# A change to a kernel

A Trainium2 kernel in Tile for eight cores. Each change is traced through the code before it is run; then its result is given, and at the end why.

## The inputs

From the reference program:

~~~python
D_MODEL = 1024
BATCH = 1
SEQ = 512
DEPTH = 2
GRID_W = 64
CTX_LEN = 256
MIX_W = D_MODEL
N_MIXERS = 4
GROUP_W = MIX_W // N_MIXERS
HEAD_DIM = 64
A_HEADS = GROUP_W // HEAD_DIM
A_KV_HEADS = A_HEADS // 2
A_WINDOW = 128
A_BLOCK = 128
B_CHUNK = 128
B_GROUPS = 4
B_GROUP_W = GROUP_W // B_GROUPS
C_POOLS = (2, 4, 8, 16)
C_GROUP_W = GROUP_W // len(C_POOLS)
D_HEADS = GROUP_W // HEAD_DIM
D_WIN_ROWS = 8
D_WIN_COLS = 16
FF_DIM = ((8 * D_MODEL + 3 * 256 - 1) // (3 * 256)) * 256
ROPE_BASE = 10000.0
NORM_EPS = 1e-6
NEG_INF = -1e30
IN_WIDTHS = (A_HEADS * HEAD_DIM, A_KV_HEADS * HEAD_DIM, A_KV_HEADS * HEAD_DIM,
             GROUP_W, GROUP_W,
             GROUP_W,
             D_HEADS * HEAD_DIM, D_HEADS * HEAD_DIM, D_HEADS * HEAD_DIM)
IN_TOTAL = sum(IN_WIDTHS)
kernel_name = "hymba_style_hybrid_dit_block"
_drawn_inputs = setup_float32
def setup_float32(seed: int = 0) -> dict:
    key = jax.random.key(0)
    ks = jax.random.split(key, 24)
    f32 = jnp.float32
    def nrm(k, shape, s):
        return jax.random.normal(k, shape, f32) * s
    D, L = D_MODEL, DEPTH
    return {
        "x": nrm(ks[0], (BATCH, SEQ, D), 1.0),
        "c": nrm(ks[1], (BATCH, D), 1.0),
        "ctx": nrm(ks[2], (BATCH, CTX_LEN, D), 1.0),
        "c_ctx": nrm(ks[3], (D,), 1.0),
        "w_mod": nrm(ks[4], (L, D, 6 * D), 0.5 * D ** -0.5),
        "b_mod": nrm(ks[5], (L, 6 * D), 0.02),
        "g_mix": 1.0 + nrm(ks[6], (L, D), 0.05),
        "g_ffn": 1.0 + nrm(ks[7], (L, D), 0.05),
        "w_in": nrm(ks[8], (L, D, IN_TOTAL), D ** -0.5),
        "w_out": nrm(ks[9], (L, MIX_W, D), MIX_W ** -0.5),
        "a_q_gain": 1.0 + nrm(ks[10], (L, HEAD_DIM), 0.05),
        "a_k_gain": 1.0 + nrm(ks[11], (L, HEAD_DIM), 0.05),
        "a_sink": nrm(ks[12], (L, A_HEADS), 0.5),
        "b_v_gain": 1.0 + nrm(ks[13], (L, GROUP_W), 0.05),
        "b_w_s": nrm(ks[14], (L, B_GROUPS, B_CHUNK, B_CHUNK), B_CHUNK ** -0.5),
        "b_b_s": 1.0 + nrm(ks[15], (L, B_GROUPS, B_CHUNK), 0.02),
        "c_w_pool": nrm(ks[16], (L, len(C_POOLS), C_GROUP_W, C_GROUP_W), C_GROUP_W ** -0.5),
        "c_scale": 1.0 + nrm(ks[17], (L, GROUP_W), 0.1),
        "d_q_gain": 1.0 + nrm(ks[18], (L, HEAD_DIM), 0.05),
        "d_k_gain": 1.0 + nrm(ks[19], (L, HEAD_DIM), 0.05),
        "d_rpb": nrm(ks[20], (L, D_HEADS, 2 * D_WIN_ROWS - 1, 2 * D_WIN_COLS - 1), 0.1),
        "w_gate": nrm(ks[21], (L, D, FF_DIM), D ** -0.5),
        "w_up": nrm(ks[22], (L, D, FF_DIM), D ** -0.5),
        "w_down": nrm(ks[23], (L, FF_DIM, D), FF_DIM ** -0.5),
    }
def setup_float32(seed=0):
    import zlib
    import numpy as np
    out = dict(_drawn_inputs(seed))
    spreads = {}
    factors = {'ctx': 2.943,
     'g_mix': 3.296,
     'g_ffn': 2.693,
     'a_q_gain': 8.0,
     'a_k_gain': 8.0,
     'a_sink': 8.0,
     'b_v_gain': 7.296,
     'b_b_s': 8.0,
     'c_scale': 3.061,
     'd_q_gain': 8.0,
     'd_k_gain': 8.0,
     'd_rpb': 39.765}
    for name, (base, spread) in spreads.items():
        noise = np.random.default_rng([zlib.crc32(name.encode()), seed]).standard_normal(out[name].shape)
        drawn = base * np.exp(spread * noise) if base else spread * noise
        out[name] = __import__('jax').numpy.asarray(drawn.astype(out[name].dtype))
    for name, factor in factors.items():
        out[name] = (out[name] * factor).astype(out[name].dtype)
    return out
def setup_inputs():
    return {k: jnp.asarray(v).astype(jnp.bfloat16) for k, v in setup_float32(0).items()}
~~~

## The kernel

This version passes the check below. Parts that the changes do not touch are left out, as marked.

~~~python
import numpy as np
import concourse.bass as bass
from concourse import mybir
BF = mybir.dt.bfloat16
F32 = mybir.dt.float32
AF = mybir.ActivationFunctionType
OP = mybir.AluOpType
AXL = mybir.AxisListType
AX = ("core_a", "core_b", "hbm")
GRP = [list(range(8))]
NEG = -1e30
def input_shard_spec():
# ... lines 13 to 25 left out
def _tables():
# ... lines 27 to 63 left out
    t["msk"] = _bf(np.concatenate([mul[:, fl], add[:, fl]], axis=2))
# ... lines 65 to 76 left out
    pc = np.zeros((8, 128, 8), np.float32)
    for r in range(8):
        if r < 4:
            pc[r, :, r] = 1.0
            pc[r, :, 5] = 1.0
        else:
            pc[r, :, 4] = NEG
            pc[r, :, 6] = 1.0
    t["pc"] = pc
    return t
def kernel(tc, ins, outs):
    nc = tc.nc
    T = {k: nc.inline_tensor(v, name="tab_" + k) for k, v in _tables().items()}
    from contextlib import ExitStack
    with ExitStack() as es:
        W = es.enter_context(tc.sbuf_pool(name="W", bufs=1))
        A = es.enter_context(tc.sbuf_pool(name="A", bufs=1))
# ... lines 94 to 97 left out
        dram = es.enter_context(tc.tile_pool(name="dram", bufs=1, space=bass.MemoryType.DRAM))
        def big():
            return PB.tile([128, 1024], F32, name="S")
        def sp(dt=F32):
            return PP.tile([128, 512 if dt == F32 else 1024], dt, name="pt")
        def sc(dt=F32):
            return PC.tile([128, 512 if dt == F32 else 1024], dt, name="bc")
        def exch(pairs, mode, stream=None, after=()):
            with ExitStack() as st:
                for t in after:
                    st.enter_context(tc.issue_after(t.ins))
# ... lines 109 to 115 left out
        gate = [None]
        def ld(out, in_, eng=None):
            d = (eng or nc.sync).dma_start(out=out, in_=in_)
            if gate[0] is not None:
                tc.add_manual_dep(d.ins, gate[0].ins.name, SYNC, reason="bulk load behind the exchange")
            return d
        pidS = nc.sync.partition_id()
        pidT = nc.tensor.partition_id()
        pidG = nc.gpsimd.partition_id()
        typ = pidS // 4
        c2 = W.tile([128, 2], BF, name="c2")
        nc.sync.dma_start(out=c2[:, 0:1], in_=ins["c"].rearrange("o d -> d o"))
        nc.scalar.dma_start(out=c2[:, 1:2], in_=ins["c_ctx"][:].rearrange("(d o) -> d o", o=1))
        wm0 = W.tile([128, 6144], BF, name="wm0", tag="wm")
        nc.sync.dma_start(out=wm0[:, 0:2048], in_=ins["w_mod"][0, :, 0:2048])
        cst = W.tile([128, 896], BF, name="cst")
        nc.scalar.dma_start(out=cst[:], in_=T["cst"][:, :])
# ... lines 133 to 135 left out
        nc.scalar.dma_start(out=xsh[0:64, :], in_=ins["x"][0])
        nc.scalar.dma_start(out=xsh[64:96, :], in_=ins["ctx"][0])
        vecr = W.tile([128, 128], BF, name="vecr")
        cs2 = W.tile([128, 2, 512], F32, name="cs2")
        cosT, sinT = cs2[:, 0, :], cs2[:, 1, :]
        pct = W.tile([128, 8], F32, name="pct")
        band = W.tile([128, 4, 96], BF, name="band")
        msk = W.tile([128, 2, 896], BF, name="msk")
        mulT, addT = msk[:, 0, :], msk[:, 1, :]
        vec2r = W.tile([16, 128], BF, name="vec2r")
        wqkv = [W.tile([128, 8, 192], BF, name=f"wqkv{l}") for l in range(2)]
        wbc = {}
# ... lines 148 to 156 left out
        rT = [W.tile([128, 896], BF, name=f"rT{l}") for l in range(2)]
        skr = W.tile([128, 2, 4], BF, name="skr")
        qoff = pidS * 64 + typ * 1024
        koff = typ * (pidS * 64 + 1280) + (1 - typ) * ((pidS // 2) * 64 + 256)
        voff = typ * (pidS * 64 + 1536) + (1 - typ) * ((pidS // 2) * 64 + 384)
        qoff, koff, voff = [nc.sync.snap(nc.s_assert_within(v, 0, 1984)) for v in (qoff, koff, voff)]
        def load_qkv(l):
            wi = ins["w_in"][l].rearrange("(k p) f -> p k f", p=128)
            ld(wqkv[l][:, :, 0:64], wi[:, :, bass.ds(qoff, 64)])
            ld(wqkv[l][:, :, 64:128], wi[:, :, bass.ds(koff, 64)])
# ... lines 167 to 173 stand in the diff
            nc.vector.memset(rp[:], 0.0)
            nc.gpsimd.dma_start(out=rp[:, :, 48:79], in_=ins["d_rpb"][:, bass.ds(pidG % 4, 1)].rearrange("l h a b -> (h a) l b"))
            nc.gpsimd.dma_start(out=scr[:].rearrange("(l a b) -> a l b", l=2, a=16)[0:15], in_=rp[:])
        def load_rT(l, eng):
            for r2 in range(2):
                o = l * 2048 + (1 - r2) * 128
                src = scr[o:o + 1]
                src = bass.AP(tensor=src.tensor, offset=src.offset, ap=[[1, 64], [128, 14], [1, 64]])
                ld(rT[l][r2 * 64:(r2 + 1) * 64, :].rearrange("p (m c) -> p m c", c=64), src, eng)
        def load_small(l):
            ws = ins["b_w_s"][l]
            ld(wsr[l][0:64], ws[:, bass.ds((pidS % 2) * 64, 64), :].rearrange("g p q -> p g q"))
            ld(wsr[l][64:96], ws[:, bass.ds((pidS % 4) * 32, 32), :].rearrange("g p q -> p g q"))
            ld(bsr[l][:, 0:64], ins["b_b_s"][l][:, bass.ds((pidS % 2) * 64, 64)])
            ld(bsr[l][:, 64:96], ins["b_b_s"][l][:, bass.ds((pidS % 4) * 32, 32)])
            nc.gpsimd.memset(wpool[l][:], 0.0)
            for g2 in range(2):
                ld(wpool[l][g2 * 64:(g2 + 1) * 64, :, g2 * 64:(g2 + 1) * 64],
                   ins["c_w_pool"][l].rearrange("(a b) c d -> b c a d", b=2)[g2])
        def load_out(l):
            wo[l] = W.tile([128, 8, 1024], BF, name=f"wo{l}", tag="wo")
            w = ins["w_out"][l]
            ld(wo[l][:, 4:8, :], w[256:768, :].rearrange("(k p) n -> p k n", p=128))
            for half, base in ((0, 0), (1, 768)):
                v = w[base:base + 256, :].rearrange("(R j p) n -> j R p n", R=4, j=4)
                for j in range(4):
                    ld(wo[l][half * 64:(half + 1) * 64, j, :], v[j])
        def load_gu(l):
            ld(wg[l][:], ins["w_gate"][l].rearrange("(k p) f -> p k f", p=128))
            ld(wu[l][:], ins["w_up"][l].rearrange("(k p) f -> p k f", p=128))
# ... lines 204 to 224 stand in the diff
        nc.vector.memset(one1[:], 1.0)
        epst = W.tile([128, 1], F32, name="epst")
        nc.vector.memset(epst[:], 1e-6)
        act = nc.scalar.activation
        V = nc.vector
        mm = nc.tensor.matmul
        def lnexp():
            return nc.scalar.preload_act_table_set("natural_log_exp_and_others")
        HS = [slice(0, 4), slice(4, 8)]
        last = [None]
# ... lines 235 to 238 left out
        def modulation(l, wm, s0, s1):
            return mod_send(l, mod_mm(wm, s0, s1), s0, s1)
        def mod_mm(wm, s0, s1):
            n = (s1 - s0) * 8
            ps = sc()
# ... lines 244 to 247 left out
        def mod_send(l, ps, s0, s1):
# ... lines 249 to 252 left out
            return mg, send([(mg[:], mp[:], "R p f -> S p R f")], "repeat", stream="m")
        def mod_finish(l, mg, s0, s1):
            n = (s1 - s0) * 8
            md = mod[l][:, s0:s1].rearrange("p s k v -> p (s k v)")
            V.tensor_reduce(md, mg[:].rearrange("p r f -> p f r"), AXL.X, OP.add)
            mv = mod[l][:, s0:s1].rearrange("p s k v -> p (s k) v")
            b = vec[:, l * 48 + s0 * 8:l * 48 + s1 * 8].unsqueeze(2).to_broadcast([128, n, 2])
            V.tensor_add(mv, mv, b)
            for s, gb in ((1, 96), (4, 112)):
                if s0 <= s < s1:
                    v = mod[l][:, s]
                    g = vec[:, gb + l * 8:gb + l * 8 + 8].unsqueeze(2).to_broadcast([128, 8, 2])
                    V.scalar_tensor_tensor(v, v, 1.0, g, OP.add, OP.mult)
        def bc(l, s, v, n, h):
            return mod[l][:, s, 4 * h:4 * h + 4, v].unsqueeze(2).to_broadcast([128, 4, n])
        class Norm:
# ... lines 269 to 281 left out
            def sums(self):
                ps = sc() if self.n == 64 else sp()
                for k in range(8):
                    mm(ps[:, 0:self.n], ones, self.sq[:, k, :], start=k == 0, stop=k == 7)
                act(self.r[:], ps[:, 0:self.n], AF.Ln, bias=epst[:])
                act(self.r[:], self.r[:], AF.Exp, scale=-0.5)
# ... lines 288 to 292 left out
            def fin(self):
                n, v = self.n, self.v
                H = [A.tile([128, 4, 16 + 8 * n], BF, name=f"H{self.tag}{h}") for h in range(2)]
                prs = []
                for h, ks in enumerate(HS):
                    in1 = bc(self.l, self.s_sc, v, n, h) if self.early else self.rb()
                    V.tensor_tensor(self.a[:, ks], self.a[:, ks], in1, OP.mult)
                    V.tensor_tensor(self.hT[:, ks], self.a[:, ks], bc(self.l, self.s_sh, v, n, h), OP.add)
                    if self.pads:
                        nc.gpsimd.memset(H[h][:, :, 0:8], 0.0)
                        nc.gpsimd.memset(H[h][:, :, 8 + 8 * n:16 + 8 * n], 0.0)
                    prs.append((H[h][:, :, 8:8 + 8 * n], self.hT[:, ks, :], "R p k t -> S p k (R t)"))
                tr = send(prs, "repeat", stream="c" if v else None)
                return self.hT, H, tr
        vec2 = W.tile([128, 16], F32, name="vec2")
        def prep_gain(l, d):
            gq = W.tile([128, 1], F32, name=f"gq{l}")
            g2 = W.tile([128, 1], F32, name=f"g2{l}")
            V.tensor_mul(gq[:], vec2[:, 10 + l:11 + l], pct[:, 5:6])
            V.tensor_mul(g2[:], vec2[:, 12 + l:13 + l], pct[:, 6:7])
# ... lines 313 to 317 left out
        def prep_bias(l, d):
            skf = W.tile([128, 1], F32, name=f"skf{l}")
            sk = W.tile([128, 1], BF, name=f"sk{l}")
            t4 = W.tile([128, 4], F32, name=f"t4{l}")
            V.tensor_tensor(t4[:], skr[:, l, :], pct[:, 0:4], OP.mult)
            V.tensor_reduce(skf[:], t4[:], AXL.X, OP.add)
            V.tensor_add(sk[:], skf[:], pct[:, 4:5])
            TT = W.tile([128, 896], BF, name=f"TT{l}")
            V.tensor_tensor(TT[:], rT[l][:], mulT, OP.mult)
            V.tensor_tensor(TT[:], TT[:], addT, OP.add)
            d.update(TT=TT, sk=sk)
        def prep_bc(l, d):
            wsT = W.tile([128, 4, 96], BF, name=f"wsT{l}")
            tp = sc(BF)
            for g in range(4):
                nc.tensor.transpose(tp[:, g * 96:(g + 1) * 96], wsr[l][:, g, :], ident[0:96, 0:96])
            V.tensor_copy(wsT[:].rearrange("p g t -> p (g t)"), tp[:, 0:384])
            bsb = W.tile([128, 2, 96], F32, name=f"bsb{l}")
            ps = sc()
            for gp in range(2):
                mm(ps[:, gp * 96:(gp + 1) * 96], sel[:, gp, :], bsr[l][:], start=True, stop=True)
            V.tensor_copy(bsb[:].rearrange("p g t -> p (g t)"), ps[:, 0:192])
            d.update(wsT=wsT, bsb=bsb)
        class QK:
            def __init__(self, l, H, n, pr, tag):
                self.l, self.H, self.n, self.pr = l, H, n, pr
                self.ss = {}
                Tn = 8 * n
                self.ps = [big(), big()] if n == 64 else [sp()]
                self.sq = A.tile([128, Tn], BF, name=f"qsq{n}")
                self.sd = A.tile([128, Tn], F32, name=f"qsd{n}")
                self.q = A.tile([64, Tn], BF, name=f"qT{tag}")
                self.k = A.tile([64, Tn], BF, name=f"kT{tag}")
                if n == 64:
                    self.qn = A.tile([128, Tn], BF, name="qn")
                    self.t1 = A.tile([128, Tn], F32, name="t1")
            def p(self, i):
                return self.ps[i][:, 0:256]
            def proj(self, i):
                for k in range(8):
                    mm(self.p(i), wqkv[self.l][:, k, 0:128], self.H[k // 4][:, k % 4, 8 + 256 * i:264 + 256 * i], start=k == 0, stop=k == 7)
            def square(self, i):
                c = slice(256 * i, 256 * i + 256)
                act(self.sq[:, c], self.p(i), AF.Square)
                if self.n == 64:
                    nc.scalar.copy(self.qn[:, c], self.p(i))
                    V.scalar_tensor_tensor(self.t1[:, c], self.p(i), self.pr["gq"][:], cosT[:, c], OP.mult, OP.mult)
            def sums(self, i):
                c = slice(256 * i, 256 * i + 256)
                ss = self.ss[i] = sp() if self.n == 64 else self.ps[i]
                mm(ss[:, 256:512], oblk, self.sq[:, c], start=True, stop=True)
                if self.n == 64:
                    mm(ss[:, 0:256], self.pr["rg"][:], self.qn[:, c], start=True, stop=True)
                act(self.sd[:, c], ss[:, 256:512], AF.Ln, bias=epst[:])
                act(self.sd[:, c], self.sd[:, c], AF.Exp, scale=-0.5)
            def rope(self, i):
                c = slice(256 * i, 256 * i + 256)
                t2 = A2.tile([128, 256], F32, name="t2")
                V.tensor_tensor(t2[:], self.ss[i][:, 0:256], sinT[:, c], OP.mult)
                V.tensor_tensor(self.t1[:, c], self.t1[:, c], t2[:], OP.add)
            def fin(self, i):
                c = slice(256 * i, 256 * i + 256)
                if self.n == 64:
                    V.tensor_tensor(self.k[:, c], self.t1[64:128, c], self.sd[64:128, c], OP.mult)
                    V.tensor_tensor(self.q[:, c], self.t1[0:64, c], self.sd[0:64, c], OP.mult)
                else:
# ... lines 384 to 398 stand in the diff
                self.pr, self.q, self.kts, self.vts, self.TT, self.asrc, self.n = pr, q, kts, vts, TT, asrc, n
                self.nk = sum(w for _, w in kts)
                self.rbo = 896 if n == 64 else 384
                self.S_, self.st, self.P, self.pt, self.PT, self.D, self.rb = {}, {}, {}, {}, {}, {}, {}
            def S(self, i, js=None):
                if i not in self.S_:
                    self.S_[i] = big() if self.n == 64 else sc()
                S = self.S_[i]
                o = 0
                for j, (kT, w) in enumerate(self.kts):
                    if js is None or j in js:
                        hasb = self.TT is not None and j == 0
                        if hasb:
                            b0 = 384 - 128 * i
                            mm(S[:, o:o + w], flip, self.TT[:, b0:b0 + w], start=True, stop=False)
                        mm(S[:, o:o + w], self.q[:, i * 128:(i + 1) * 128], kT[:, 0:w], start=not hasb, stop=True)
                    o += w
                if js is None or len(self.kts) - 1 in js:
                    mm(S[:, o:o + 1], ident, self.pr["sk"][:], start=True, stop=True)
            def sm(self, i):
                S, nk = self.S_[i], self.nk
                st = self.st[i] = A2.tile([128, 4], F32, name="st")
                V.tensor_reduce(st[:, 0:1], S[:, 0:nk + 1], AXL.X, OP.max, negate=True)
                P = self.P[i] = A2.tile([128, nk + 1], BF, name=f"P{self.n}")
                act(P[:], S[:, 0:nk + 1], AF.Exp, bias=st[:, 0:1], accum_out=st[:, 1:2])
            def T(self, i):
                nk = self.nk
                nkt = nk // 128
                st, S = self.st[i], self.S_[i]
# ... lines 428 to 430 left out
                pt = sp(BF)
# ... lines 432 to 436 left out
                mm(S[0:64, self.rbo:self.rbo + 128], one1[:], D[:], start=True, stop=True)
# ... lines 438 to 440 left out
                nc.scalar.copy(rb[:], S[0:64, self.rbo:self.rbo + 128])
                nc.scalar.copy(PT[:, hk:nkt], pv[:, hk:nkt])
            def pv(self, i):
                nd = 128 // self.n
                ps = sp()
                for kt, (v, vi) in enumerate(self.vts):
                    mm(ps[0:64, 0:128], v[:, vi, :], self.PT[i][:, kt, :], start=kt == 0, stop=kt == len(self.vts) - 1)
                V.tensor_tensor(self.asrc[:, i * nd:(i + 1) * nd, :], ps[0:64, 0:128].rearrange("p (s t) -> p s t", s=nd),
                                self.rb[i][:].rearrange("p (s t) -> p s t", s=nd), OP.mult)
            def send(self, tag):
                att = A.tile([128, 4, self.n], BF, name=f"att{tag}", tag=f"att{self.n}")
                tr = send([(att[:], self.asrc[:], "R (j p) S t -> S (R p) j t")], "rearrange", stream="c" if self.n == 32 else None)
                return att, tr
        class Mix:
            def __init__(self, l, pr, streams):
                self.l, self.pr, self.streams = l, pr, streams
# ... lines 457 to 460 left out
                self.vps = sc()
                self.ups = sc()
                self.cps, self.cins = {}, {}
            def uv(self, j):
                l = self.l
                hT, H, n = self.streams[j]
                o = self.offs[j]
                dv = 2 if n == 64 else 4
                for k in range(8):
                    mm(self.vps[:, j * 256:j * 256 + 256], H[k // 4][:, k % 4, bass.ds((pidT // dv) * 128 + 8, 128)],
                       wbc[l][:, k, 256:512], start=k == 0, stop=k == 7)
                for m in range(2):
                    for k in range(8):
                        mm(self.ups[:, m * 96 + o:m * 96 + o + n], wbc[l][:, k, m * 128:(m + 1) * 128], hT[:, k, :], start=k == 0, stop=k == 7)
            def gelu(self):
                ns, Wd = len(self.streams), self.Wd
                act(self.gv[:, 0:ns], self.vps[:].rearrange("p (a b) -> p a b", a=2)[:, 0:ns], AF.Gelu_apprx_tanh)
                act(self.u[:, :, 0:Wd], self.ups[:, 0:192].rearrange("p (m t) -> p m t", m=2)[:, :, 0:Wd], AF.Gelu_apprx_tanh)
                lnexp()
            def c(self, j):
                hT, H, n = self.streams[j]
                w = n + 16
                cps = sc()
                for k in range(8):
                    mm(cps[0:w, 0:256], H[k // 4][:, k % 4, bass.ds(pidT * n, w)], wbc[self.l][:, k, 512:768], start=k == 0, stop=k == 7)
                self.cps[j] = cps
# ... lines 487 to 493 stand in the diff
                for j in range(len(self.streams)):
                    bs = A.tile([128, 6], F32, name=f"bst{j}")
                    V.bn_stats(bs[:], self.gv[:, j])
                    mv = A.tile([128, 4], F32, name=f"bmv{j}")
                    V.bn_aggr(mv[:, 0:2], bs[:])
                    act(mv[:, 2:3], mv[:, 1:2], AF.Ln, bias=epst[:])
                    act(mv[:, 3:4], mv[:, 2:3], AF.Exp, scale=-0.5)
                    mvs.append(mv)
                self.mvs = mvs
            def vhat(self):
                for j, mv in enumerate(self.mvs):
                    vh = A.tile([128, 256], BF, name=f"vh{j}")
                    V.tensor_scalar(vh[:], self.gv[:, j], mv[:, 0:1], mv[:, 3:4], OP.subtract, OP.mult)
                    self.vh.append(vh)
            def pool(self):
                l, Wd = self.l, self.Wd
                pps = sc()
                for j, ((hT, H, n), o) in enumerate(zip(self.streams, self.offs)):
                    cin = self.cins[j]
                    for g in range(4):
                        mm(pps[(g % 2) * 64:(g % 2) * 64 + 64, (g // 2) * 96 + o:(g // 2) * 96 + o + n],
                           cin[:, g * 64:(g + 1) * 64], band[0:n + 16, g, o:o + n], start=True, stop=True)
# ... lines 516 to 518 left out
            def z(self):
                l, Wd = self.l, self.Wd
                zps = sc()
                zv = zps[:, 0:192].rearrange("p (m t) -> p m t", m=2)
                for (hT, H, n), o, vh in zip(self.streams, self.offs, self.vh):
                    for g in range(4):
                        mm(zv[(g % 2) * 64:(g % 2) * 64 + 64, g // 2, o:o + n], vh[:, g * 64:(g + 1) * 64],
                           self.pr["wsT"][:, g, o:o + n], start=True, stop=True)
                ops_ = sc()
# ... lines 528 to 533 left out
                for gp in range(2):
                    V.scalar_tensor_tensor(zt[:, gp, 0:Wd], zv[:, gp, 0:Wd], vec2[:, 6 + 2 * l + gp:7 + 2 * l + gp],
                                           self.pr["bsb"][:, gp, 0:Wd], OP.mult, OP.add)
                V.tensor_tensor(mb[:, 0:2, 0:Wd], zt[:, :, 0:Wd], self.u[:, :, 0:Wd], OP.mult)
        class Out:
            def __init__(self, l, mb, o, xt, n, tag):
# ... lines 540 to 542 left out
                self.ps = [(big() if n == 64 else sc())[:, 0:4 * n].rearrange("p (d t) -> p d t", d=4) for _ in range(2)]
# ... lines 544 to 555 left out
                ks = HS[h]
                V.tensor_tensor(self.x1[:, ks], self.ps[h], bc(self.l, 2, self.v, self.n, h), OP.mult)
                V.tensor_tensor(self.x1[:, ks], self.x1[:, ks], self.xt[:, ks], OP.add)
        class FFN:
            def __init__(self, l, H, n, xt, chunks=None):
                self.l, self.H, self.n, self.xt = l, H, n, xt
                self.v = 0 if n == 64 else 1
                self.Tn = 8 * n
                self.av = A.tile([128, 3, self.Tn], BF, name=f"act{n}")
                self.x2 = A.tile([128, 8, n], F32, name="x2x" if n == 64 else "x2c")
                self.chunks = chunks or [[0, 1, 2, 3], [4, 5, 6, 7]]
# ... lines 567 to 578 stand in the diff
                    mm(self.ps[f][0:M, o:o + self.Tn], wt[:, k, f * 128:f * 128 + M], self.H[k // 4][:, k % 4, 8:8 + self.Tn], start=k == 0, stop=k == 7)
            def silu(self, f):
                M = 128 if f < 2 else 96
                ps, Tn = self.ps[f], self.Tn
                if self.n == 64:
                    s = A2.tile([128, Tn], BF, name="sg")
                    act(s[0:M], ps[0:M, 0:Tn], AF.Silu)
                    V.tensor_tensor(self.av[0:M, f, :], ps[0:M, Tn:2 * Tn], s[0:M], OP.mult)
                    return
                t = self.t[f] = A2.tile([128, Tn], F32, name="sgc")
                V.tensor_scalar(t[0:M], ps[0:M, 0:Tn], -1.0, 43.0, OP.mult, OP.min)
                act(t[0:M], t[0:M], AF.Exp)
                act(t[0:M], t[0:M], AF.Ln, bias=1.0)
                act(t[0:M], t[0:M], AF.Exp, scale=-1.0)
            def gate(self, f):
                M = 128 if f < 2 else 96
                ps, Tn, t = self.ps[f], self.Tn, self.t[f]
                V.tensor_tensor(t[0:M], ps[0:M, 0:Tn], t[0:M], OP.mult)
                V.tensor_tensor(self.av[0:M, f, :], ps[0:M, Tn:2 * Tn], t[0:M], OP.mult)
            def down(self, c, d):
                ch = self.chunks[c]
                if d == 0:
                    self.src = A.tile([128, 8, len(ch), self.n], BF, name=f"ds{self.n}{c}", tag=f"ds{self.n}{c}" if c < 2 else "ds320")
                dt = ch[d]
                ps = sp() if self.n == 64 or d % 2 else sc()
# ... lines 604 to 610 stand in the diff
                return send([(dst[:], self.src[:], "R p S d t -> S p R d t")], "rearrange",
                            stream="c" if self.n == 32 else (None, "b", "d")[c])
            def reduce(self, c):
                ch = self.chunks[c]
                n, x2, dc = self.n, self.x2, len(ch)
                ps = big()
                for r in range(8):
                    mm(ps[:, 0:dc * n], ident, self.dst[c][:, r].rearrange("p d t -> p (d t)"), start=r == 0, stop=r == 7)
                for o in range(0, dc, 4):
                    ks = slice(ch[o], ch[o] + min(4, dc))
                    m = ks.stop - ks.start
# ... lines 622 to 628 stand in the diff
        act(cs[:], c2[:], AF.Silu)
        lnexp()
        mg, trm = modulation(0, wm0, 0, 2)
        load_rT(0, nc.gpsimd)
        xT = A.tile([128, 8, 64], F32, name="xT0")
        xTc = A.tile([128, 8, 32], F32, name="xT0c")
        tp = sc(BF)
        for k in range(8):
            nc.tensor.transpose(tp[:, k * 96:(k + 1) * 96], xsh[:, k * 128:(k + 1) * 128], ident[0:96, 0:96])
        tv = tp[:, 0:768].rearrange("p (k t) -> p k t", k=8)
        V.tensor_copy(xT[:], tv[:, :, 0:64])
# ... lines 640 to 645 left out
            ncx.half(h)
        nx.sums()
        ncx.sums()
        tp = sc(BF)
        nc.tensor.transpose(tp[:, 0:128], vecr[:], ident)
        vec = W.tile([128, 128], F32, name="vec")
        V.tensor_copy(vec[:], tp[:, 0:128])
        nx.pre()
        ncx.pre()
        mod_finish(0, mg, 0, 2)
# ... lines 656 to 665 stand in the diff
        ld(band[:].rearrange("p a b -> p (a b)"), T["band"][bass.ds(pidS, 1)].rearrange("o p g f -> (o p) (g f)"))
        load_out(0)
        load_gu(0)
        load_rT(1, nc.sync)
        tp = sc(BF)
        nc.tensor.transpose(tp[:, 0:16], vec2r[:], ident[0:16, 0:16])
        V.tensor_copy(vec2[:], tp[:, 0:16])
        prs = [dict(), dict()]
# ... lines 674 to 694 stand in the diff
            at.T(0)
            at.T(1)
            f[1]()
            at.S(2)
            at.sm(2)
            at.pv(0)
            at.S(3)
            at.sm(3)
            at.pv(1)
            f[2]()
            at.T(2)
            at.T(3)
            f[3]()
# ... lines 708 to 743 stand in the diff
            ld(wm1[:, h * 2048:(h + 1) * 2048], ins["w_mod"][1, :, h * 2048:(h + 1) * 2048])
        gate[0] = tra
        load_dn(0)
        mx.pool()
        mx.z()
        atc.S(0)
        atc.S(1)
        ox = Out(0, mx.mb, 0, xT, 64, "x0")
        ox.mbpart()
        mod_finish(0, later[0], 2, 6)
        atc.sm(0)
        atc.sm(1)
        atc.T(0)
        atc.T(1)
# ... lines 758 to 765 left out
        nx.sums()
        mps = mod_mm(wm1, 0, 6)
        _, H2x, trx = nx.fin()
        mg1, _ = mod_send(1, mps, 0, 6)
        oc = Out(0, mx.mb, 64, xTc, 32, "c0")
        oc.mbpart()
        ncx = Norm(0, oc.x1, 32, 3, 4, "c")
        for h in range(2):
            oc.attpart(attc, h)
            ncx.half(h)
        ncx.sums()
        _, H2c, trc = ncx.fin()
        gate[0] = trc
        load_qkv(1)
        load_uv(1)
# ... lines 781 to 806 stand in the diff
        fx.reduce(0)
        nx.half(0)
        for d in range(4, 8):
            fc.down(0, d)
        fc.a2a(0)
# ... lines 812 to 817 stand in the diff
        load_out(1)
        load_gu(1)
        fc.reduce(0)
        ncx = Norm(1, fc.x2, 32, 0, 1, "c")
        ncx.half(0)
        ncx.half(1)
# ... lines 824 to 849 stand in the diff
        mx.pool()
        mx.z()
        ox = Out(1, mx.mb, 0, fx.x2, 64, "x1")
        ox.mbpart()
        nx = Norm(1, ox.x1, 64, 3, 4, "x")
        for h in range(2):
            ox.attpart(att, h)
            nx.half(h)
# ... lines 858 to 864 stand in the diff
            w = len(ch)
            xb = A2.tile([128, w, 64], BF, name="xb")
            V.tensor_copy(xb[:], fx.x2[:, ch[0]:ch[0] + w])
            tp = sc(BF)
            for k in range(w):
                nc.tensor.transpose(tp[0:64, k * 128:(k + 1) * 128], xb[:, k, :], ident)
            osrc = A2.tile([64, 128 * w], BF, name="osrc")
            V.tensor_copy(osrc[:], tp[0:64, 0:128 * w])
            og = W.tile([64, 8, 128 * w], BF, name=f"og{c}", tag=("wm", "wbc", "wo")[c])
            send([(og[:], osrc[:], "R p f -> S p R f")], "repeat", stream=("o", "p", "q")[c])
            nc.sync.dma_start(out=outs[0][0].rearrange("(r t) d -> t r d", r=8)[:, :, ch[0] * 128:(ch[0] + w) * 128], in_=og[:])
~~~

## The check

Each version is built for the chip and then run in the instruction-level simulator with its race detector on. The run must end, and the outputs must be finite and agree with the reference within bounds. A version can fail by a data race, a semaphore race, a deadlock, NaN or inf, wrong values, a read of memory that it has not written, or a refusal by the build. The simulator fills memory that was never written with NaN and refuses most reads of bytes that still belong to an earlier tile. Tile gives a tile its slot at its first write; tiles of one tag take their slots in the order in which the code first writes them, while other ready work may be reordered; a deadlock over slots is found when the kernel is built.

## Change 1, to the kernel above

~~~diff
--- before.py
+++ after.py
@@ -167,7 +167,8 @@
             ld(wqkv[l][:, :, 128:192], wi[:, :, bass.ds(voff, 64)])
         def load_uv(l):
             wbc[l] = W.tile([128, 8, 768], BF, name=f"wbc{l}", tag="wbc")
-            ld(wbc[l][:, :, 0:512], ins["w_in"][l].rearrange("(k p) f -> p k f", p=128)[:, :, 512:1024])
+            for h in (1, 0):
+                ld(wbc[l][:, :, 256 * h:256 * h + 256], ins["w_in"][l].rearrange("(k p) f -> p k f", p=128)[:, :, 512 + 256 * h:768 + 256 * h])
         def load_c(l):
             ld(wbc[l][:, :, 512:768], ins["w_in"][l].rearrange("(k p) f -> p k f", p=128)[:, :, 1024:1280])
         def load_rpb():
@@ -204,21 +205,11 @@
         def load_dn(l):
             ld(wd[l][:, 0:2, :], ins["w_down"][l][0:256].rearrange("(k p) f -> p k f", p=128))
             ld(wd[l][0:96, 2, :], ins["w_down"][l][256:352])
+        nc.vector.memset(vec2r[:], 0.0)
         load_rpb()
         ld(cs2[:].rearrange("p a b -> p (a b)"), T["cs"][bass.ds(typ, 1)].rearrange("o p f -> (o p) f"))
         ld(vecr[0:96, :], ins["b_mod"].rearrange("l (k p) -> (l k) p", p=128))
         ld(vecr[96:112, :], ins["g_mix"].rearrange("l (k p) -> (l k) p", p=128))
-        ld(vecr[112:128, :], ins["g_ffn"].rearrange("l (k p) -> (l k) p", p=128))
-        nc.vector.memset(vec2r[:], 0.0)
-        ld(vec2r[10:12, 0:64], ins["a_q_gain"][:, :])
-        ld(vec2r[10:12, 64:128], ins["a_k_gain"][:, :])
-        ld(vec2r[12:14, 0:64], ins["d_q_gain"][:, :])
-        ld(vec2r[12:14, 64:128], ins["d_k_gain"][:, :])
-        ld(vec2r[2:6, :], ins["c_scale"].rearrange("l (k p) -> (l k) p", p=128))
-        ld(vec2r[6:10, :], ins["b_v_gain"].rearrange("l (k p) -> (l k) p", p=128))
-        ld(pct[:], T["pc"][bass.ds(pidS, 1)].rearrange("o p f -> (o p) f"))
-        sk_ap = ins["a_sink"][:, :]
-        ld(skr[:], bass.AP(tensor=sk_ap.tensor, offset=sk_ap.offset, ap=[[0, 128], [4, 2], [1, 4]]))
         ENG = mybir.EngineType
         es.enter_context(tc.manual_schedule(engines={ENG.PE, ENG.Activation, ENG.DVE, ENG.SP}))
         one1 = W.tile([128, 64], BF, name="one1")
@@ -384,15 +375,15 @@
                     gq = self.pr["gq"]
                     V.scalar_tensor_tensor(self.k[:, c], self.p(i)[64:128], gq[64:128], self.sd[64:128, c], OP.mult, OP.mult)
                     V.scalar_tensor_tensor(self.q[:, c], self.p(i)[0:64], gq[0:64], self.sd[0:64, c], OP.mult, OP.mult)
-        def v_proj(l, H, n, tag, pool=None):
+        def v_proj(l, H, n, tag, on_act=False):
             nt = 8 * n // 128
-            ps = (pool or sp)()
+            ps = sp()
             for t in range(nt):
                 for k in range(8):
                     mm(ps[:, t * 64:(t + 1) * 64], H[k // 4][:, k % 4, 8 + 128 * t:136 + 128 * t],
                        wqkv[l][:, k, 128:192], start=k == 0, stop=k == 7)
             v = A.tile([128, nt, 64], BF, name=f"v{tag}")
-            V.tensor_copy(v[:].rearrange("p a b -> p (a b)"), ps[:, 0:nt * 64])
+            (nc.scalar.copy if on_act else V.tensor_copy)(v[:].rearrange("p a b -> p (a b)"), ps[:, 0:nt * 64])
             return v
         class Att:
             def __init__(self, pr, q, kts, vts, TT, asrc, n):
@@ -487,7 +478,7 @@
             def cin(self, j):
                 w = self.streams[j][2] + 16
                 cin = self.cins[j] = A.tile([w, 256], BF, name=f"cin{w - 16}")
-                V.tensor_copy(cin[:], self.cps[j][0:w, 0:256])
+                nc.scalar.copy(cin[:], self.cps[j][0:w, 0:256])
             def ln(self):
                 self.vh = []
                 mvs = []
@@ -567,12 +558,10 @@
                 self.dst = []
                 self.ps = {}
                 self.t = {}
-            def up(self, f, w, nwarm=0):
+            def up(self, f, w):
                 M = 128 if f < 2 else 96
                 if w == 0:
                     self.ps[f] = big() if self.n == 64 else (big() if f else sc())
-                    if nwarm:
-                        warm(self.ps[f], nwarm)
                 o = w * self.Tn
                 wt = (wg, wu)[w][self.l]
                 for k in range(8):
@@ -604,7 +593,7 @@
                 for f in range(3):
                     M = 128 if f < 2 else 96
                     mm(ps[:, 0:self.Tn], wd[self.l][0:M, f, dt * 128:(dt + 1) * 128], self.av[0:M, f, :], start=f == 0, stop=f == 2)
-                (V.tensor_copy if d % 2 else nc.scalar.copy)(self.src[:, :, d, :], ps[:, 0:self.Tn].rearrange("p (s t) -> p s t", s=8))
+                (nc.scalar.copy if d % 2 else V.tensor_copy)(self.src[:, :, d, :], ps[:, 0:self.Tn].rearrange("p (s t) -> p s t", s=8))
             def a2a(self, c):
                 dst = A.tile([128, 8, len(self.chunks[c]), self.n], BF, name=f"dd{self.n}{c}", tag=f"dd{self.n}{c}" if c < 2 else "dd320")
                 self.dst.append(dst)
@@ -622,7 +611,8 @@
                     g = mod[self.l][:, 5, ks, self.v].unsqueeze(2).to_broadcast([128, m, n])
                     V.tensor_tensor(x2[:, ks], ps[:, o * n:(o + m) * n].rearrange("p (d t) -> p d t", d=m), g, OP.mult)
                     V.tensor_tensor(x2[:, ks], x2[:, ks], self.xt[:, ks], OP.add)
-        def warm(ps, n):
+        def warm(n):
+            ps = sc()
             for _ in range(n):
                 mm(ps[:, 0:512], ident, cst[:, 0:512], start=True, stop=True)
         cs = W.tile([128, 2], BF, name="cs")
@@ -656,10 +646,21 @@
         hTx, Hx, trx = nx.fin()
         hTc, Hc, trc = ncx.fin()
         gate[0] = trm
+        ld(msk[:].rearrange("p a b -> p (a b)"), T["msk"][bass.ds(typ, 1)].rearrange("o p f -> (o p) f"))
         load_qkv(0)
+        ld(vecr[112:128, :], ins["g_ffn"].rearrange("l (k p) -> (l k) p", p=128))
+        ld(vec2r[10:12, 0:64], ins["a_q_gain"][:, :])
+        ld(vec2r[10:12, 64:128], ins["a_k_gain"][:, :])
+        ld(vec2r[12:14, 0:64], ins["d_q_gain"][:, :])
+        ld(vec2r[12:14, 64:128], ins["d_k_gain"][:, :])
+        ld(vec2r[2:6, :], ins["c_scale"].rearrange("l (k p) -> (l k) p", p=128))
+        ld(vec2r[6:10, :], ins["b_v_gain"].rearrange("l (k p) -> (l k) p", p=128))
+        ld(pct[:], T["pc"][bass.ds(pidS, 1)].rearrange("o p f -> (o p) f"))
+        sk_ap = ins["a_sink"][:, :]
+        ld(skr[:], bass.AP(tensor=sk_ap.tensor, offset=sk_ap.offset, ap=[[0, 128], [4, 2], [1, 4]]))
+        gate[0] = trx
+        load_uv(0)
         gate[0] = trc
-        load_uv(0)
-        ld(msk[:].rearrange("p a b -> p (a b)"), T["msk"][bass.ds(typ, 1)].rearrange("o p f -> (o p) f"))
         load_c(0)
         ld(wm0[:, 2048:6144], ins["w_mod"][0, :, 2048:6144])
         load_small(0)
@@ -674,21 +675,29 @@
         prep_gain(0, prs[0])
         prep_gain(1, prs[1])
         nop = lambda: None
-        def qkv_x(l, Hx, pr, nwarm):
+        def qkv_x(l, Hx, pr):
             qx = QK(l, Hx, 64, pr, "x")
-            warm(qx.ps[0], nwarm)
             for i in range(2):
                 qx.proj(i)
                 qx.square(i)
             for i in range(2):
                 qx.sums(i)
-            if l == 0:
-                prep_bias(0, pr)
             for i in range(2):
                 qx.rope(i)
                 qx.fin(i)
-            return qx
+            vx = v_proj(l, Hx, 64, "x")
+            return qx, vx
+        def kv_c(l, Hc, pr):
+            qc = QK(l, Hc, 32, pr, "c")
+            qc.proj(0)
+            qc.square(0)
+            qc.sums(0)
+            qc.fin(0)
+            vc = v_proj(l, Hc, 32, "c", True)
+            return qc, vc
         def attention(at, f):
+            at.S(0)
+            at.S(1)
             at.sm(0)
             at.sm(1)
             f[0]()
@@ -708,36 +717,29 @@
             at.pv(2)
             at.pv(3)
         pr = prs[0]
-        qx = qkv_x(0, Hx, pr, 10)
+        prep_bias(0, pr)
+        warm(10)
+        qx, vx = qkv_x(0, Hx, pr)
+        qc, vc = kv_c(0, Hc, pr)
         mx = Mix(0, pr, [(hTx, Hx, 64), (hTc, Hc, 32)])
         mx.uv(0)
-        qc = QK(0, Hc, 32, pr, "c")
-        qc.proj(0)
-        qc.square(0)
-        qc.sums(0)
-        qc.fin(0)
-        mx.uv(1)
-        mx.gelu()
         asrc = A.tile([64, 8, 64], BF, name="asrc")
         asrcc = A.tile([64, 8, 32], BF, name="asrcc")
-        at = Att(pr, qx.q, [(qx.k, 512), (qc.k, 256)], None, pr["TT"], asrc, 64)
-        for i in range(2):
-            at.S(i)
-        vx = v_proj(0, Hx, 64, "x")
-        vc = v_proj(0, Hc, 32, "c")
         vcl = [(vc, i) for i in range(2)]
-        at.vts = [(vx, i) for i in range(4)] + vcl
+        at = Att(pr, qx.q, [(qx.k, 512), (qc.k, 256)], [(vx, i) for i in range(4)] + vcl, pr["TT"], asrc, 64)
         atc = Att(pr, qc.q, [(qc.k, 256)], vcl, None, asrcc, 32)
         later = []
-        def f1():
-            later.append(modulation(0, wm0, 2, 6)[0])
         def f2():
+            mx.c(0)
             mx.c(1)
             mx.cin(0)
             mx.cin(1)
+            later.append(modulation(0, wm0, 2, 6)[0])
+            mx.ln()
+        def f3():
             prep_bc(0, pr)
-            mx.ln()
-        attention(at, [lambda: mx.c(0), f1, f2, mx.vhat])
+            mx.vhat()
+        attention(at, [lambda: mx.uv(1), mx.gelu, f2, f3])
         att, tra = at.send("x0")
         wm1 = W.tile([128, 6144], BF, name="wm1", tag="wm")
         for h in range(3):
@@ -781,26 +783,38 @@
         load_small(1)
         fx = FFN(0, H2x, 64, ox.x1)
         fc = FFN(0, H2c, 32, oc.x1, [list(range(8))])
-        def up_x(fx, nwarm):
+        def up_x(fx, mid=nop):
             for f in range(3):
                 for w in range(2):
-                    fx.up(f, w, nwarm if f + w == 0 else 0)
+                    fx.up(f, w)
                 fx.silu(f)
+                if f == 0:
+                    mid()
             lnexp()
         def down(F):
             for c, ch in enumerate(F.chunks):
                 for d in range(len(ch)):
                     F.down(c, d)
                 F.a2a(c)
-        up_x(fx, 3)
-        mod_finish(1, mg1, 0, 6)
         prep_bias(1, prs[1])
+        warm(3)
+        up_x(fx, lambda: mod_finish(1, mg1, 0, 6))
         for f in range(3):
             for w in range(2):
                 fc.up(f, w)
-            fc.silu(f)
-            fc.gate(f)
-        down(fx)
+            if f < 2:
+                fc.silu(f)
+                fc.gate(f)
+        fx.down(0, 0)
+        fc.silu(2)
+        fx.down(0, 1)
+        fc.gate(2)
+        fx.down(0, 2)
+        fx.down(0, 3)
+        fx.a2a(0)
+        for d in range(4):
+            fx.down(1, d)
+        fx.a2a(1)
         for d in range(4):
             fc.down(0, d)
         nx = Norm(1, fx.x2, 64, 0, 1, "x", True)
@@ -812,6 +826,7 @@
         fx.reduce(1)
         nx.half(1)
         nx.sums()
+        warm(2)
         hTx, Hx, trx = nx.fin()
         gate[0] = trx
         load_c(1)
@@ -824,26 +839,19 @@
         ncx.sums()
         hTc, Hc, trc = ncx.fin()
         pr = prs[1]
-        qx = qkv_x(1, Hx, pr, 4)
+        prep_bc(1, pr)
+        warm(2)
+        qx, vx = qkv_x(1, Hx, pr)
+        qc, vc = kv_c(1, Hc, pr)
         mx = Mix(1, pr, [(hTx, Hx, 64)])
         mx.uv(0)
-        qc = QK(1, Hc, 32, pr, "c")
-        qc.proj(0)
-        qc.square(0)
-        qc.sums(0)
-        qc.fin(0)
-        mx.gelu()
-        at = Att(pr, qx.q, [(qx.k, 512), (qc.k, 256)], None, pr["TT"], asrc, 64)
-        for i in range(2):
-            at.S(i)
-        vx = v_proj(1, Hx, 64, "x")
-        vc = v_proj(1, Hc, 32, "c")
-        at.vts = [(vx, i) for i in range(4)] + [(vc, i) for i in range(2)]
+        at = Att(pr, qx.q, [(qx.k, 512), (qc.k, 256)], [(vx, i) for i in range(4)] + [(vc, i) for i in range(2)], pr["TT"], asrc, 64)
         def f2():
+            mx.c(0)
             mx.cin(0)
-            prep_bc(1, pr)
             mx.ln()
-        attention(at, [lambda: mx.c(0), nop, f2, mx.vhat])
+            warm(2)
+        attention(at, [nop, mx.gelu, f2, mx.vhat])
         att, tra = at.send("x1")
         gate[0] = tra
         load_dn(1)
@@ -858,7 +866,8 @@
         nx.sums()
         _, H2x, trx = nx.fin()
         fx = FFN(1, H2x, 64, ox.x1, [[0, 1, 2, 3], [4, 5], [6, 7]])
-        up_x(fx, 9)
+        warm(9)
+        up_x(fx)
         down(fx)
         for c, ch in enumerate(fx.chunks):
             fx.reduce(c)
~~~

### Trace

1. The hunks in order.
   - `load_uv`: one DMA into `wbc[l][:, :, 0:512]` becomes two 256-column DMAs, h = 1 then h = 0.
   - Preamble: the `vec2r` memset moves up. The loads of `vecr[112:128]`, six slices of `vec2r`, `pct` and `skr` leave this place.
   - `v_proj`: the `pool` argument goes; `on_act` selects `nc.scalar.copy`. PSUM comes from `sp()`.
   - `cin`: the copy PSUM to SBUF moves to ScalarE.
   - `up`: `nwarm` goes.
   - `down`: the parity of the ACT and DVE copies swaps.
   - `warm(n)`: takes its own `sc()` tile.
   - After `fin()` of both norms: `msk`, `vecr[112:128]`, `vec2r`, `pct` and `skr` loads arrive; `load_uv(0)` gets `gate[0] = trx`.
   - `qkv_x`, `kv_c`, `attention`: regrouped; `at.S(0)` and `at.S(1)` move inside.
   - Layer 0 attention: `prep_bias` moves forward, `mx.uv(1)`, `mx.gelu`, `mx.c` and `modulation` move among the callbacks.
   - FFN 0: `mod_finish(1, …)` goes into `mid`; `fx.down` is interleaved with `fc.silu(2)` and `fc.gate(2)`.
   - `warm(2)` before `nx.fin()`; layer 1 attention regrouped like layer 0; `warm(9)` before `up_x`.

2. `load_uv` bounds. h = 1 gives destination 256:512 and source 512+256 = 768 up to 1024. h = 0 gives destination 0:256 and source 512:768. Together they cover 0:512 from 512:1024, as the one DMA did, with no overlap. Closed by the slice `512 + 256 * h:768 + 256 * h`.

3. The moved `vec2r` loads. Is every reader later in the code? The reader is `nc.tensor.transpose(tp[:, 0:16], vec2r[:], ident[0:16, 0:16])`, which stands after `load_rT(1, nc.sync)`. The new loads stand before `load_uv(0)`, so before it. Rows 2:6, 6:10, 10:12 and 12:14 are loaded; rows 0:2 and 14:16 come from `nc.vector.memset(vec2r[:], 0.0)`, which is still earlier than all of them. All 16 rows are written before the read.

4. `pct`, `skr` and `msk`. `prep_gain(0, …)` reads `pct[:, 5:6]` after the new loads. `prep_bias(0, pr)` reads `skr`, `pct`, `rT[0]` and `mulT`; it now runs just before `warm(10)`, after `ld(msk…)`, `ld(pct…)`, `ld(skr…)` and `load_rT(0, nc.gpsimd)`. Each has its writer first.

5. `vecr`. It is a `[128, 128]` tile, declared as `vecr = W.tile([128, 128], BF, name="vecr")`. The printed writers after the change are:
   - `ld(vecr[0:96, :], ins["b_mod"]…)` in the preamble;
   - `ld(vecr[96:112, :], ins["g_mix"]…)` in the preamble;
   - `ld(vecr[112:128, :], ins["g_ffn"]…)`, now after `load_qkv(0)`.
   
   The reader is `nc.tensor.transpose(tp[:, 0:128], vecr[:], ident)`, followed by `V.tensor_copy(vec[:], tp[:, 0:128])`. Does the reader stand before or after the third load? The code order is `ncx.sums()`, this transpose, the copy into `vec`, `nx.pre()`, `ncx.pre()`, `mod_finish(0, mg, 0, 2)`, then the hunk whose context is `hTx, Hx, trx = nx.fin()`, `hTc, Hc, trc = ncx.fin()`, `gate[0] = trm`, and only then the moved load. The transpose is therefore first in code order.

6. Could the dependency tracking make the transpose wait for the later load? Dependencies come from the history of accesses in code order, so a read traced before a write gives a write-after-read edge: the load waits for the transpose. The reverse edge does not exist. Two further facts hold the load late: it is gated on `trm` through `ld`, and it sits on the SP queue, which is among the manually scheduled engines, behind `msk` and the three `wqkv[0]` loads. So rows 112 to 127 are not written when PE reads them.

7. Could another writer have filled rows 112:128? No printed line sets `vecr` to zero; the memset in the preamble is of `vec2r`. Some lines between the tile's declaration and the transpose are left out; none shows a write, and before the change the g_ffn rows had their own explicit load. The verdict rests on the printed writers.

8. What follows from that read? The transpose reads all 128 partitions of `vecr`, 16 of them never written, and the simulator holds NaN there. The Trainium skill's TensorE page describes a transpose as a matmul with the data and an identity as operands, so these rows enter the PE. At best only `vec[:, 112:128]` receives the bad values, since row r becomes column r. Those columns are then read in `mod_finish` for s = 4, through `gb = 112`: `vec[:, gb + l * 8:gb + l * 8 + 8]`, that is columns 112:120 for layer 0 and 120:128 for layer 1. The FFN norm scale of both layers is lost. The late load writes `vecr`, but no later line transposes it again into `vec`.

9. Remaining places, first the PSUM of `warm`. Each `warm` takes an `sc()` tile that nothing reads, writes 512 fp32 columns, which is one 2 KiB bank, with `start=True`, and is released at its last matmul. The operand `cst[:, 0:512]` lies inside 896 columns. Slot counts of that pool are left out, but this tile holds its slot only over a run of matmuls on PE.

10. Moved copies. `nc.scalar.copy` from PSUM into SBUF bf16 in `v_proj` and `cin` is legal: the Trainium skill's PSUM page lets ScalarE read PSUM. `cin` has `[w, 256]` with w = 80 or 48, matching `self.cps[j][0:w, 0:256]`.

11. Layer 0 callbacks. Is `gelu` after both `uv` calls? `mx.uv(0)` stands before `attention`, `mx.uv(1)` is `f[0]`, `mx.gelu` is `f[1]`. `f2` then calls `mx.c(0)`, `mx.c(1)`, both `cin` and `mx.ln()`, which reads `gv` written by `gelu`. `f3` writes `wsT` before `mx.z()` reads it. In layer 1 `prep_bc(1, pr)` comes before `mx.z()` too. Closed.

12. FFN 0. `fc.silu(2)` creates `t[2]` and `fc.gate(2)` reads it and writes `av[0:96, 2]`; the first `fc.down(0, d)` comes after `fx.a2a(1)`. `fx.down` reads only `fx.av`, complete at the end of `up_x`. `mod_finish(1, mg1, 0, 6)` is called once, at f == 0, before the first use of `mod[1]` in layer 1. Closed.

13. Weighing. One fault is found, and it is the same on every schedule: the transpose of `vecr` reads rows 112:128 before their only printed writer. It is met early, before the first norm's `fin`. It is a read of unwritten memory at its root, with NaN as its content, so the forecast is a refused read of never-written bytes; a report worded as NaN is the nearest alternative. The other moves close.

Verdict before the run: it reads memory that it has not written, or goes out of bounds (chance of passing: 3 in 100).

### Result

The version produced NaN or inf.

~~~text
concourse.bass_interp.WorkerFailure: Worker process crashed during simulation: 1 (exit code 1), 2 (exit code 1), 3 (exit code 1), 4 (exit code 1), 5 (exit code 1), 6 (exit code 1), 7 (exit code 1), 8 (exit code 1)
Worker 1 raised bass_rust.NonfiniteError: bc_342 has 2048 nan elements, 12.5%
(The other workers' errors are in this exception's `raised`, and on stderr.)
~~~

## Trying a fix

Steps 5 to 8 found this fault. The 2048 nan elements of bc_342 are 16 columns, 112:128, times 128 partitions; 12.5% makes the whole 128 by 128, the transpose of vecr. The g_ffn rows must be loaded before that transpose, so that one load returns to the preamble.

~~~diff
--- before.py
+++ after.py
@@ -211,4 +211,5 @@
         ld(vecr[0:96, :], ins["b_mod"].rearrange("l (k p) -> (l k) p", p=128))
         ld(vecr[96:112, :], ins["g_mix"].rearrange("l (k p) -> (l k) p", p=128))
+        ld(vecr[112:128, :], ins["g_ffn"].rearrange("l (k p) -> (l k) p", p=128))
         ENG = mybir.EngineType
         es.enter_context(tc.manual_schedule(engines={ENG.PE, ENG.Activation, ENG.DVE, ENG.SP}))
@@ -649,5 +650,4 @@
         ld(msk[:].rearrange("p a b -> p (a b)"), T["msk"][bass.ds(typ, 1)].rearrange("o p f -> (o p) f"))
         load_qkv(0)
-        ld(vecr[112:128, :], ins["g_ffn"].rearrange("l (k p) -> (l k) p", p=128))
         ld(vec2r[10:12, 0:64], ins["a_q_gain"][:, :])
         ld(vec2r[10:12, 64:128], ins["a_k_gain"][:, :])
~~~

All 128 rows of vecr are now written by loads that stand before the transpose, so it waits for them and vec holds no NaN. The patch adds no tile and no count. The build already accepted the order of slots. What remains is a second fault in the regrouped attention or FFN code that the early stop hid; the printed readers of pct, skr, msk and vec2r all follow their writers, so that risk is small. Chance of passing: 90 in 100.

The patched version passed the check.

The run confirms the misplaced load as the fault that stopped the version, and shows no second fault behind it; the patched version was not run on a chip. The patch cures it, since the write now precedes the read. It gives up one part of the change, the later place of the g_ffn load. By the same rule another place before the transpose, such as just ahead of it, would also order the write first; that was not run.

## Why change 1 failed

Tile takes dependencies in traced order, so a load traced after a read can only wait for that read, never feed it. The NaN comes from the simulator's fill. Before the change, the load's place in the preamble protected the transpose.

No chip was used. The printed code shows harm there: stale bytes would land in columns that `mod_finish` multiplies in as the FFN gain.

The trace in hindsight. Steps 5 to 8 decided the case. Step 13 is false in "the forecast is a refused read of never-written bytes": the read was allowed and its output held NaN, the alternative it ranked second. Step 12 is false in "`fx.down` reads only `fx.av`": its matmul also reads `wd[self.l]`; the ordering of `av` still holds. The result bears out step 7, which rested on the printed writers: no left-out line made the rows finite. The share in the message also fits step 8's "at best", with the NaN kept to 16 columns. Step 9 left the slot counts of the `sc()` pool open; the patched version keeps that `warm` and passes.

To carry over. When a change moves the load of one slice of a shared tile later, find the first read that touches any of that slice, here a transpose of all of `vecr[:]`, and check that the slice's write still comes before it in code order.
